# A change to a kernel

A Trainium2 kernel in Tile. Each change is traced through the code before it is run; then its result is given, and at the end why.

## The inputs

From the reference program:

~~~python
D_MODEL = 1024
BATCH = 1
SEQ = 256
DEPTH = 2
HEAD_DIM = 64
D_MIX = D_MODEL
GROUP_W = D_MIX // 4
N_HEADS_A = GROUP_W // HEAD_DIM
N_HEADS_B = GROUP_W // HEAD_DIM
N_GROUPS_C = 4
N_GROUPS_D = 4
MOBA_BLOCK = 256
MOBA_TOPK = 3
QBLOCK = 128
ROPE_THETA = 500000.0
ROPE_DIM = HEAD_DIM // 4
SGU_CHUNK = 128
POOL_WINDOWS = (2, 4, 8, 16)
D_FF = 2816
CONV_WIDTH = 3
DN_ALPHA = (2 * DEPTH) ** 0.25
DN_BETA = (8 * DEPTH) ** -0.25
LN_EPS = 1e-5
IN_SIZES = (GROUP_W, GROUP_W, GROUP_W, GROUP_W, GROUP_W, GROUP_W, N_HEADS_B, GROUP_W, GROUP_W, GROUP_W)
IN_SPLITS = tuple(int(s) for s in np.cumsum(IN_SIZES)[:-1])
N_IN = int(sum(IN_SIZES))
CHUNK = 64
DN_HEADS = 8
DN_DK = 128
DN_DV = 128
DN_WIDTH = DN_HEADS * DN_DK
CONV_K = 4
SA_HEADS = 8
SA_HD = 128
SA_WIDTH = SA_HEADS * SA_HD
IDX_HEADS = 8
IDX_HD = 64
TOPK_MAX = 256
Q_BLOCK = 128
XA_HEADS = 4
XA_HD = 256
XA_WIDTH = XA_HEADS * XA_HD
N_MEM = 256
ROPE_DIV = 4
D_FF_2 = ((8 * D_MODEL // 3 + 255) // 256) * 256
def setup_inputs(seed=0):
    out = dict(first_inputs(seed))
    for name, value in second_inputs(seed + 1).items():
        if name != "x":
            out[name + "_2"] = value
    return out
def setup_inputs(seed=0):
    import zlib
    import numpy as np
    out = dict(_drawn_inputs(seed))
    spreads = {}
    factors = {'b_forget': 33.104,
     'sgu_ln_g': 3.576,
     'sgu_ln_b': 5.495,
     'norm_mem_2': 8.0,
     'dn_norm_2': 14.483,
     'norm_final_2': 8.074,
     'norm_ffn_2': 5.857}
    for name, (base, spread) in spreads.items():
        noise = np.random.default_rng([zlib.crc32(name.encode()), seed]).standard_normal(out[name].shape)
        drawn = base * np.exp(spread * noise) if base else spread * noise
        out[name] = __import__('jax').numpy.asarray(drawn.astype(out[name].dtype))
    for name, factor in factors.items():
        out[name] = (out[name] * factor).astype(out[name].dtype)
    return out
~~~

## The kernel

This version passes the check below. Parts that the changes do not touch are left out, as marked.

~~~python
import math
from collections import deque
from contextlib import ExitStack
import numpy as np
import concourse.bass as bass
import concourse.tile as tile
from concourse import mybir
from concourse._compat import with_exitstack
F32 = mybir.dt.float32
F32R = mybir.dt.float32r
I32 = mybir.dt.int32
AF = mybir.ActivationFunctionType
# ... lines 13 to 17 left out
D = 1024
S = 256
KT = 8
DFF = 2816
# ... lines 22 to 24 left out
DQ, DK, DV, DZ, DB, DA = 0, 1024, 2048, 3072, 4096, 4104
SQ, SK, SV, IQ, IK, IW, XQ, GL = 4112, 5136, 6160, 7184, 7696, 7760, 7768, 8792
def _host_consts():
    f = np.float32
    i = np.arange(128)
    ident = np.eye(128, dtype=f)
# ... lines 31 to 69 left out
class Fut:
    def __init__(self):
        self.at = None
        self.val = None
# ... lines 74 to 80 left out
class Order:
# ... lines 82 to 93 left out
    def spawn(self, gen, prio=1):
        def go():
            self.seq += 1
            self.procs.append(Proc(gen, prio, self.seq))
        self.later(go)
# ... lines 99 to 105 left out
    def set(self, f, val=True, extra=0.0):
        p = self.cur
        def go():
            f.at, f.val = max(p.last, self.now) + self.LAT + extra, val
        self.later(go)
    def give(self, name, n=1, extra=0.0):
        p = self.cur
        def go():
            self.tok[name].extend([max(p.last, self.now) + self.LAT + extra] * n)
        self.later(go)
# ... lines 116 to 157 left out
    def run(self):
        while self.procs:
# ... lines 160 to 204 left out
            end = s + cost
# ... lines 206 to 216 left out
class Eng:
    def __init__(self, o, eng, kind):
        self._o, self._e, self._k = o, eng, kind
    def __getattr__(self, name):
        f = getattr(self._e, name)
        o, kind = self._o, self._k
        def call(out, *a, rkeys=None, wkeys=None, **k):
            ins = [x for x in list(a) + [v for q, v in k.items() if q != "accum_out"] if hasattr(x, "tensor")]
            n = _size(out)
            if name in ("tensor_reduce", "bn_stats", "max"):
                n = _size(ins[0])
            ps = out.tensor.name in o.psum or any(x.tensor.name in o.psum for x in ins)
            reads = rkeys if rkeys is not None else [x.tensor.name for x in ins]
            writes = wkeys if wkeys is not None else [out.tensor.name]
            if k.get("accum_out") is not None:
                writes = writes + [k["accum_out"].tensor.name]
            if kind == "V":
                rate = 1.92e3 if name in ("tensor_copy", "tensor_scalar") and not ps else 0.96e3
                o.op("dve", 0.069 + n / rate * (8 if name == "reciprocal" else 1), reads, writes, lambda: f(out, *a, **k))
            else:
                base = (0.052 if ps else 0.094) + n / 1.2e3
                tb = TABLES.get(a[1]) if name == "activation" else None
                def cost():
                    if tb and tb != o.table:
                        o.table = tb
                        return base + 1.28
                    return base
                o.op("act", cost, reads, writes, lambda: f(out, *a, **k))
        return call
class Ten:
# ... lines 247 to 256 left out
    def transpose(self, out, in_, ident):
        self._o.op("pe", 0.109, [in_.tensor.name], [out.tensor.name], lambda: self._e.transpose(out, in_, ident))
@with_exitstack
def stack_kernel(ctx: ExitStack, tc: tile.TileContext, A: dict, out: bass.AP, dbg=None):
    nc = tc.nc
    o = Order()
    V, SC, PE, GP = Eng(o, nc.vector, "V"), Eng(o, nc.scalar, "S"), Ten(o, nc.tensor), nc.gpsimd
    def pool(name, bufs, **k):
        return ctx.enter_context(tc.tile_pool(name=name, bufs=bufs, **k))
    const = pool("const", 1)
    wraw = pool("wraw", NRAW)
    wsp = pool("wsp", NHL)
    ps = pool("ps", 8, space=PSUM)
    dram = pool("dram", 1, space=DRAM)
    s2 = pool("s2", NS)
    small = pool("small", 2)
    ctx.enter_context(tc.manual_schedule())
    def show(name, t, ap):
        if dbg is not None and name in dbg:
            store(dbg[name][:, t], ap)
    def bank():
        t_ = ps.tile([128, 512], F32, tag="ps", name="ps")
        o.psum.add(t_.tensor.name)
        return t_
    o.new_bank = bank
    o.tok = {"ps": [0.0] * 8, "s2": [0.0] * NS, "raw": [0.0] * NRAW, "hl": [0.0] * NHL}
    ONE = ("ps", 1)
    def slot(shape, name, dt=F32):
        return s2.tile(shape, dt, tag="s2", name=name)
    def S2(n):
        return ("s2", n)
    def r32(ap):
        return ap.bitcast(F32)
    def load(eng, dst, src, us=3.0):
        key = dst.tensor.name
        def go():
            eng.dma_start(dst, src)
            o.ready[key] = max(o.ready.get(key, 0.0), o.now + us)
        o.later(go)
    def store(dst, src):
        o.later(lambda: nc.sync.dma_start(dst, src))
    ident = const.tile([128, 128], F32, name="ident")
    load(nc.sync, ident, A["c_id"])
    xres = [const.tile([128, D], F32, name=f"xres{t}") for t in range(2)]
    load(nc.sync, xres[0], A["x"][0, 0:128, :], 4.0)
# ... lines 302 to 304 left out
    lm = const.tile([128, 7, 128], I32, name="lm")
# ... lines 306 to 308 left out
    def pack(name, ap, per):
        n = 1
        for d in ap.shape:
            n *= d
        flat = bass.AP(tensor=ap.tensor, offset=ap.offset, ap=[[128, n // 128], [1, 128]])
        for i in range(n // 128 // per):
            pcols[f"{name}{i}"] = row[0] + i * per
        spans.append((row[0], flat))
        row[0] += n // 128
    pack("pscale", A["pool_scale"], 2)
# ... lines 319 to 324 stand in the diff
    pack("c4", A["conv_w_2"], 24)
    pack("bg", A["b_gate_2"], 8)
    nslot = -(-row[0] // 128)
    pcol = const.tile([128, nslot, 128], F32, name="pcol")
    pcolf = pcol.rearrange("p a b -> p (a b)")
    def pc(name, i, n=1):
        a = pcols[name] + i
        return pcolf[:, a:a + n]
    def bcast(ap1, n, offset=0):
        return bass.AP(tensor=ap1.tensor, offset=ap1.offset + offset, ap=[[0, 128], [1, n]])
    def small_bc(name, ap1, n):
        t_ = const.tile([128, n], F32, name=name)
        load(GP, t_, bcast(ap1, n))
        return t_
# ... lines 339 to 341 left out
    bforg = small_bc("bforg", A["b_forget"], 8)
    def params():
        n = -(-nslot // 4)
        yield S2(n)
        prow = [slot([128, 4, 128], "prow") for _ in range(n)]
        V.memset(prow[-1], 0.0)
        for r0, ap2 in spans:
            m, done = ap2.shape[0], 0
            while done < m:
                s_, p_ = divmod(r0 + done, 128)
                k = min(m - done, 128 - p_)
                load(GP, prow[s_ // 4][p_:p_ + k, s_ % 4, :], ap2[done:done + k, :], 8.0)
                done += k
        for i in range(n):
            yield [prow[i]]
            k = min(4, nslot - 4 * i)
            p = yield ONE
            p = p.rearrange("p (a b) -> p a b", b=128)
            for j in range(k):
                PE.transpose(p[:, j, :], prow[i][:, j, :], ident)
# ... lines 362 to 364 left out
        o.give("s2", n)
    alog = small_bc("alog", A["a_log_2"], 16)
    dtb = small_bc("dtb", A["dt_bias_2"], 16)
    dnn = small_bc("dnn", A["dn_norm_2"], 256)
    load(GP, lm, A["c_lm"], 20.0)
    def rsqrt(y, v, n):
        t_ = small.tile([128, n], F32, tag=f"rs{n}", name="rs")
        V.tensor_scalar(t_.bitcast(I32), v.bitcast(I32), 1, None, op0=ALU.logical_shift_right)
        V.tensor_scalar(y.bitcast(I32), t_.bitcast(I32), -1.0, float(0x5F3759DF), op0=ALU.mult, op1=ALU.add)
        for _ in range(3):
# ... lines 375 to 380 stand in the diff
        d = small.tile([128, n], F32, tag=f"lp_d{n}", name="lp_d")
        m = small.tile([128, n], F32, tag=f"lp_m{n}", name="lp_m")
        SC.activation(a, x_, AF.Abs)
        SC.activation(a, a, AF.Exp, scale=-1.0)
        yield [a]
        V.tensor_scalar(u, a, 1.0, None, op0=ALU.add)
        V.tensor_scalar(d, u, -1.0, None, op0=ALU.add)
        V.tensor_scalar(m, d, 0.0, None, op0=ALU.is_equal)
        V.tensor_tensor(d, d, m, op=ALU.add)
# ... lines 390 to 392 left out
        V.tensor_tensor(u, u, a, op=ALU.mult)
        V.tensor_tensor(u, u, d, op=ALU.mult)
        V.tensor_tensor(m, m, a, op=ALU.mult)
        V.tensor_tensor(dst, u, m, op=ALU.add)
    def split(hi, lo, src):
        SC.copy(hi, src)
        V.tensor_tensor(lo, src, r32(hi), op=ALU.subtract)
    stream = []
    weights = []
    class W:
        def __init__(self, parts, kt, n):
            self.parts, self.kt, self.n = parts, kt, n
            self.raw, self.got = Fut(), Fut()
            weights.append(self)
    def wcols(ap, n=256):
        return W([(ap, 0, n)], KT, n)
    def wrows(ap):
        return W([(ap, 0, D)], 2, D)
    def loader():
        for i, w in enumerate(weights):
            yield ("raw", 1)
            if i == 1:
                load(nc.sync, xres[1], A["x"][0, 128:256, :], 8.0)
            if i == 2:
                load(nc.sync, cst, A["c_f32"], 13.0)
            w.t_raw = wraw.tile([128, w.kt, w.n], F32, tag="raw", name="raw")
# ... lines 419 to 422 left out
    class Split:
        def __init__(self):
            self.at = {"hi": 0, "lo": 0}
        def prio(self, which):
            return lambda: -0.5 if self.at[which] <= state["used"] + 1 else 0.7
        def run(self, which):
            for i, w in enumerate(weights):
                self.at[which] = i
                if which == "hi":
                    yield w.raw
                    yield ("hl", 1)
                    w.hi = wsp.tile([128, w.kt, w.n], F32R, tag="hi", name="whi")
                    w.lo = wsp.tile([128, w.kt, w.n], F32R, tag="lo", name="wlo")
                    w.name = w.hi.tensor.name
# ... lines 437 to 453 left out
    def sub(pair, k, ts=slice(None)):
        hi, lo = pair
        return hi[k // 2][:, k % 2, ts], lo[k // 2][:, k % 2, ts]
    def prod3(p, ah, al, bh, bl, first, last):
        PE.matmul(p, ah, bh, start=first, stop=False, dep=False)
        PE.matmul(p, ah, bl, start=False, stop=False, dep=False)
        PE.matmul(p, al, bh, start=False, stop=last, dep=False)
    class X:
        def __init__(self):
            self.f = [Fut(), Fut()]
            self.pair = None
        def new(self, name):
            self.pair = ([slot([128, 2, S], name + "h", F32R) for _ in range(4)],
                         [slot([128, 2, S], name + "l", F32R) for _ in range(4)])
            return self
    def upto(w, k):
        def f():
            t_ = 0.0
            for k0, key in getattr(w, "cuts", [(0, "")]):
                if k0 < k:
                    if key not in o.ready:
                        return None
                    t_ = max(t_, o.ready[key])
# ... lines 477 to 483 left out
    def run_fm(w, x, cb, m=256):
        p = yield ONE
        q = p.rearrange("p (f t) -> p f t", f=2)
        yield x.f
        using(w)
        for f in range(max(1, m // 128)):
            mm_ = min(128, m)
            for k0 in range(0, KT, 4):
                yield upto(w, k0 + 4)
                for k in range(k0, k0 + 4):
                    c = slice(f * 128, f * 128 + mm_)
                    xh, xl = sub(x.pair, k)
                    prod3(q[:mm_, f, :], w.hi[:, k, c], w.lo[:, k, c], xh, xl, k == 0, k == KT - 1)
        o.give("hl", 1)
        o.spawn(cb(q), 0)
# ... lines 499 to 504 left out
    def run_tm(ws, x, cbs):
        ps_ = []
        for w in ws:
            p = yield ONE
            ps_.append(p.rearrange("p (t n) -> p t n", t=2))
        for t in range(2):
            yield x.f[t]
            for w, p, cb in zip(ws, ps_, cbs):
                using(w)
                yield from half_tm(p[:, t, :], t, w, x)
                if t == 1:
                    o.give("hl", 1)
                    o.spawn(cb(p), 0)
    def run_tm_wide(w, x, cb):
        ps_ = []
        using(w)
        for t in range(2):
            p = yield ONE
            yield x.f[t]
            yield from half_tm(p[:, :w.n], t, w, x)
            ps_.append(p)
        o.give("hl", 1)
        o.spawn(cb(ps_), 0)
    class KAcc:
        def __init__(self, n):
            self.n, self.i, self.acc = n, 0, None
            self.f = [Fut(), Fut()]
    def run_k(ks, chunks):
        if ks.acc is None:
            b = yield ("ps", 4)
            ks.acc = [b[:2], b[2:]]
        base = ks.i
        ks.i += len(chunks)
        for t in range(2):
            for j, (w, hf) in enumerate(chunks):
                hi, lo = yield hf
                using(w)
                for k in range(2):
                    yield upto(w, k + 1)
                    a, b = hi[:, k, t * 128:t * 128 + 128], lo[:, k, t * 128:t * 128 + 128]
                    first, last = base + j == 0 and k == 0, base + j == ks.n - 1 and k == 1
                    for ph in range(3):
                        for h in range(2):
                            c = slice(h * 512, h * 512 + 512)
                            PE.matmul(ks.acc[t][h], b if ph == 2 else a, (w.lo if ph == 1 else w.hi)[:, k, c],
                                      start=first and ph == 0, stop=last and ph == 2, dep=False)
                if t == 1:
                    o.give("hl", 1)
                    o.give("s2", 2)
            if base + len(chunks) == ks.n:
                o.set(ks.f[t])
    def add(gen):
        stream.append(gen)
    def run_stream():
        for g in stream:
            yield from g
    def call(fn):
        fn()
        return
        yield
    def turn(src):
        yield [src]
        p = yield ONE
        p = p.rearrange("p (f t) -> p f t", f=2)
        for f in range(2):
            for t in range(2):
# ... lines 571 to 598 stand in the diff
        s1 = small.tile([128, 1], F32, tag="ss1", name="ss1")
        rs = small.tile([128, 1], F32, tag="rstd", name="rstd")
        for h in range(2):
# ... lines 602 to 618 stand in the diff
                load(nc.sync, mt[h], A["mem_2"][0, t * 128:t * 128 + 128, h * 512:h * 512 + 512], 6.0)
            yield mt
            xn = [slot([128, 512], "xn") for _ in range(2)]
            yield from rms_scale(xn, mt)
            for q in range(2):
                yield [xn[q]]
                p = yield ONE
                p = p.rearrange("p (k t) -> p k t", k=4)
                for k in range(4):
                    PE.transpose(p[:, k, :], xn[q][:, k * 128:k * 128 + 128], ident)
                yield [p]
# ... lines 630 to 652 stand in the diff
            if not filler:
                return
            l, u = filler.pop(0)
            def put(p, l=l, u=u):
                yield S2(1)
                yield [p]
                st = slot([128, 2, 256], "mst")
                SC.copy(st, p)
# ... lines 661 to 672 stand in the diff
        pi = small.tile([128, 2], I32, tag="posi", name="posi", bufs=1)
        for t in range(2):
            load(GP, pi[:, t:t + 1], A["positions_2"][0, t * 128:t * 128 + 128].rearrange("(p o) -> p o", o=1))
        pf = small.tile([128, 2], F32, tag="posf", name="posf", bufs=1)
        ang = small.tile([128, 2, 24], F32, tag="ang", name="ang", bufs=1)
        n_ = small.tile([128, 2, 24], F32, tag="angn", name="angn", bufs=1)
# ... lines 679 to 685 left out
        def parts(x_, k):
            o_, left = [], x_
            for _ in range(k):
                e = math.floor(math.log2(left))
                q = 2.0 ** (e - 5)
                c_ = math.floor(left / q) * q
                o_.append(c_)
                left -= c_
            return o_
        TWO_PI = 2 * math.pi
        for step, k in ((TWO_PI * 4096, 8), (TWO_PI, 8)):
            V.tensor_scalar(n_, ang, float(np.float32(1.0 / step)), magic, op0=ALU.mult, op1=ALU.add)
# ... lines 698 to 700 left out
        pif = float(np.float32(math.pi))
        V.tensor_scalar(n_, ang, pif, None, op0=ALU.is_gt)
        V.scalar_tensor_tensor(ang, n_, -TWO_PI, ang, op0=ALU.mult, op1=ALU.add)
        V.tensor_scalar(n_, ang, -pif, None, op0=ALU.is_lt)
        V.scalar_tensor_tensor(ang, n_, TWO_PI, ang, op0=ALU.mult, op1=ALU.add)
        yield [ang]
        SC.activation(sn, ang, AF.Sin)
        SC.activation(hs, ang, AF.Sin, scale=0.5)
        yield [hs]
        V.tensor_tensor(hs, hs, hs, op=ALU.mult)
# ... lines 711 to 717 left out
    def rope(x_, tab, nh, half):
# ... lines 719 to 721 left out
        def tb(lo, hi):
            return tab[:, :, None, lo:hi].to_broadcast([128, 2, nh, hi - lo])
# ... lines 724 to 727 left out
    def acq(n):
        yield S2(n)
    def hold(f, own=True):
        def cb(p):
            if own:
                yield S2(1)
            yield [p]
            t_ = slot([128, 2, 256], "hold")
            SC.copy(t_, p)
            o.give("ps")
            o.set(f, t_)
        return cb
    def roped(f, tab, nh, half, own=True):
        def cb(p):
            yield S2(2 if own else 1)
            yield [p]
            s_ = slot([128, 2, 256], "rp")
            SC.copy(s_, p)
            o.give("ps")
            yield [s_]
            rope(s_.rearrange("p t (h d) -> p t h d", h=nh), tab, nh, half)
            p2 = yield from turn(s_)
            t_ = slot([128, 2, S], "rpT")
            SC.copy(t_, p2)
            o.give("ps")
            o.give("s2", 1)
            o.set(f, t_)
        return cb
    def attn2(scores, addm, scale, v_of, put):
        Pt = [slot([128, 2, 128], "P0"), slot([128, 2, 256], "P1")]
        for t in range(2):
# ... lines 759 to 762 left out
            p = yield ONE
# ... lines 764 to 767 left out
            V.scalar_tensor_tensor(P_, p, scale, addm(t), op0=ALU.mult, op1=ALU.add)
# ... lines 769 to 771 left out
            for i in range(2):
                SC.activation(P_[:, i, :], P_[:, i, :], AF.Exp, bias=nm[:, i:i + 1], accum_out=sm[:, i:i + 1])
# ... lines 774 to 777 left out
        for i in range(2):
            yield [Pt[1]]
            p = yield ONE
            PE.transpose(p[:, 0:128], Pt[0][:, i, :], ident)
            PE.transpose(p[:, 128:256], Pt[1][:, i, 0:128], ident)
            PE.transpose(p[:, 256:384], Pt[1][:, i, 128:256], ident)
            yield [p]
            pT = slot([128, 384], "pT")
            SC.copy(pT, p[:, 0:384])
            o.give("ps")
            yield [pT]
# ... lines 789 to 798 stand in the diff
                gb.append(t_)
        if x is not None:
# ... lines 801 to 807 stand in the diff
            for h in range(2):
                V.scalar_tensor_tensor(s_[h], xres[t][:, h * 512:h * 512 + 512], ALPHA, ks.acc[t][h], op0=ALU.mult, op1=ALU.add)
                V.bn_stats(st[:, h, :], s_[h])
# ... lines 811 to 838 stand in the diff
            for h in range(2):
                c = slice(h * 512, h * 512 + 512)
                V.tensor_tensor(xres[t][:, c], xres[t][:, c], ks.acc[t][h], op=ALU.add)
            o.give("ps", 2)
            o.set(f[t])
            show(name, t, xres[t])
    def first_block(l, xT, x_next):
        win = A["w_in"][l]
        pw = small.tile([128, 2, 64], F32, tag="pw", name="pw", bufs=2)
        spill = small.tile([128, 4, 16], F32, tag="spill", name="spill", bufs=1)
        yT = [Fut() for _ in range(4)]
        def new_y():
            return slot([128, 2, S], "yh", F32R), slot([128, 2, S], "yl", F32R)
        def small_attn(fq, fk, fv, addm, q, nfree):
# ... lines 853 to 855 left out
            yield S2(2)
            y = new_y()
            for par in range(2):
                add_ = (yield from addm(par)) if addm else None
                yield S2(4)
                b = yield ONE
# ... lines 862 to 865 left out
                def put(i):
                    return yp[r, i, :]
                    yield
                def am(t):
# ... lines 870 to 872 left out
                    return m[:, None, :].to_broadcast([128, 2, 128 * (t + 1)])
                yield from attn2(scores, am, 0.125, lambda k, i: v_[:, k, (2 * i + par) * 64:(2 * i + par) * 64 + 64], put)
                yield [yp]
                split(y[0][r], y[1][r], yp[r])
                o.give("ps")
                o.give("s2", 4 + (2 if addm else 0))
            o.give("s2", nfree)
            o.set(yT[q], y)
        fb = [Fut() for _ in range(3)]
        gates = {}
        def b_v(ps_):
            yield S2(1)
            yield ps_
            vb = slot([128, 2, 260], "vb")
            for t in range(2):
                SC.copy(vb[:, t, :], ps_[t][:, :260])
            o.give("ps", 2)
            o.set(fb[2], vb)
# ... lines 891 to 896 left out
            yield from log1pexp(lp, flf, 8)
# ... lines 898 to 988 left out
        def c_u(p):
# ... lines 990 to 1001 left out
            for g in range(4):
                V.scalar_tensor_tensor(gu[:, :, g * 64:g * 64 + 64], pm[:, g], pc(f"sgub{l}", g), gu[:, :, g * 64:g * 64 + 64],
                                       op0=ALU.add, op1=ALU.mult)
            o.give("ps")
            p2 = yield from turn(gu)
            y = new_y()
            split(y[0], y[1], p2)
            o.give("ps")
            o.give("s2", 3)
            o.set(yT[2], y)
        f_band = Fut()
        def bands():
            yield S2(2)
            band = slot([128, 4, 128], "band")
            load(GP, band, A["c_band"][0:128])
            band1 = slot([128, 4, 128], "band1")
            load(GP, band1, A["c_band"][128:256])
            load(GP, spill, A["c_spill"])
            load(GP, pw, A["pool_w"][l].rearrange("(a b) c d -> (b c) a d", b=2))
            o.set(f_band, (band, band1))
        def d_p(p):
            yield S2(4)
            yield [p]
            dp = slot([128, 2, 256], "dp")
            SC.copy(dp, p)
# ... lines 1027 to 1029 left out
            b = yield ONE
            pp = b.rearrange("p (f t) -> p f t", f=2)
            for g in range(4):
                q = pp[(g % 2) * 64:(g % 2) * 64 + 64, g // 2, :]
# ... lines 1034 to 1037 left out
            yield [pp]
            pld = slot([128, 2, 256], "pld")
            SC.copy(pld, pp)
            o.give("ps")
            yield [pld]
            b = yield ONE
            pp = b.rearrange("p (f t) -> p f t", f=2)
            for g in range(4):
                r = slice((g % 2) * 64, (g % 2) * 64 + 64)
                PE.matmul(pp[r, g // 2, :], pw[r, g // 2, :], pld[r, g // 2, :], start=True, stop=True)
            yield [pp]
            V.tensor_tensor(pld, pp, pc(f"pscale{l}", 0, 2)[:, :, None].to_broadcast([128, 2, 256]), op=ALU.mult)
            o.give("ps")
            y = new_y()
            split(y[0], y[1], pld)
            o.give("s2", 4)
            o.set(yT[3], y)
        add(call(lambda: (o.spawn(sgu_w(), 4), o.spawn(bands(), 4))))
        if l == 0:
            add(call(lambda: (o.spawn(params(), 4), o.spawn(mem_norm(), 5))))
        add(run_tm([wcols(win[:, 1796:2052])], xT, [c_v]))
        add(run_tm([wcols(win[:, 1540:1796])], xT, [c_u]))
        add(run_tm([wcols(win[:, 2052:2308])], xT, [d_p]))
# ... lines 1061 to 1066 stand in the diff
        ch = [(wrows(wo[c * 256:c * 256 + 256, :]), yT[c]) for c in (0, 1, 2, 3)]
        add(run_k(ks1, ch[0:1]))
# ... lines 1069 to 1076 stand in the diff
        hs = [Fut() for _ in range(11)]
# ... lines 1078 to 1085 stand in the diff
                    SC.activation(c_[:, f, :], p[:, f, :], AF.Identity, bias=pc(f"cb{l}", ft), scale=pc(f"cw{3 * l + 2}", ft))
                    for j, sh in ((1, 1), (0, 2)):
                        V.scalar_tensor_tensor(c_[:, f, sh:], p[:, f, :S - sh], pc(f"cw{3 * l + j}", ft), c_[:, f, sh:],
                                               op0=ALU.mult, op1=ALU.add)
                o.give("ps")
                cvs[i, s_] = c_
                if s_ == 0:
                    yield [c_]
                    SC.activation(c_, c_, AF.Silu)
                    return
                yield S2(2)
                g = cvs[i, 0]
                V.tensor_tensor(g, g, c_, op=ALU.mult)
                h = slot([128, 2, S], "hh", F32R), slot([128, 2, S], "hl", F32R)
                split(h[0], h[1], g)
                o.give("s2", 2)
                o.set(hs[i], h)
            return cb
# ... lines 1104 to 1119 stand in the diff
        add(call(lambda: o.spawn(norm_in(f_in, f"nmix{l}", hT), 0)))
        nt = small.tile([128, 2, 88], F32, tag="nt", name="nt", bufs=1)
        beta = small.tile([128, 2, 8], F32, tag="beta", name="beta", bufs=1)
        ga = small.tile([128, 2, 8], F32, tag="ga", name="ga", bufs=1)
        gc = small.tile([128, 2, 8], F32, tag="gc", name="gc", bufs=1)
        egl = small.tile([128, 8], F32, tag="egl", name="egl", bufs=1)
        eg1 = small.tile([128, 8], F32, tag="eg1", name="eg1", bufs=1)
        f_nt, f_g, f_z = Fut(), Fut(), Fut()
        def narrow(p):
            yield S2(1)
            yield [p]
            nf = slot([128, S], "nf")
            SC.copy(nf[:88, :], p[:88, 0, :])
            o.give("ps")
            yield [nf]
            p = yield ONE
            for t in range(2):
                PE.transpose(p[:, t * 88:t * 88 + 88], nf[:88, t * 128:t * 128 + 128], ident[:88, :88])
# ... lines 1138 to 1140 left out
            o.give("s2", 1)
            o.set(f_nt)
# ... lines 1143 to 1148 left out
            yield from log1pexp(lp, gaf, 16)
# ... lines 1150 to 1156 left out
            p = yield ONE
# ... lines 1158 to 1162 left out
            V.tensor_tensor(egl, p[:, 16:24], gc[:, 0, :], op=ALU.subtract)
# ... lines 1164 to 1167 left out
            o.set(f_g)
        fiq = [Fut(), Fut()]
        f_mask = Fut()
        def index():
            yield f_nt
            iw = small.tile([128, 2, 8], F32, tag="iw", name="iw", bufs=1)
            V.tensor_scalar(iw, nt[:, :, 80:88], float(8 ** -0.5 * 64 ** -0.5), None, op0=ALU.mult)
            ik = small.tile([128, 2, 2, 64], F32, tag="ik", name="ik", bufs=1)
            ikT = small.tile([128, S], F32, tag="ikT", name="ikT", bufs=1)
# ... lines 1177 to 1224 left out
        odT.pair = ([None] * 4, [None] * 4)
# ... lines 1226 to 1247 left out
        def delta(g, fk, fq, fv, fz):
            ts = [slice(0, 128), slice(128, 256)]
# ... lines 1250 to 1455 left out
        def delta_units(g):
            fk, fq, fv, fz = Fut(), Fut(), Fut(), Fut()
            dst, vdst, gate_z, proc, vals = delta(g, fk, fq, fv, fz)
            for base, d, f in ((DK, dst(0), fk), (DQ, dst(1), fq), (DV, vdst, fv)):
                c0 = base + g * 256
# ... lines 1461 to 1463 left out
            c0 = DZ + g * 256
            add(run_tm([wcols(win[:, c0:c0 + 256])], hT, [gate_z]))
        osX = X()
        osX.pair = ([None] * 4, [None] * 4)
        f_os = [Fut() for _ in range(4)]
        def sel(g, fk, fq, fv):
# ... lines 1470 to 1477 left out
            def put(i):
# ... lines 1479 to 1491 left out
        def sel_units(g):
            fk, fq, fv = Fut(), Fut(), Fut()
            for base, f in ((SK, fk), (SQ, fq)):
                c0 = base + g * 256
                add(run_tm([wcols(win[:, c0:c0 + 256])], hT, [roped(f, rope2[:, :, 0:64], 2, 16, False)]))
            c0 = SV + g * 256
# ... lines 1498 to 1500 left out
        oxX.pair = ([None] * 4, [None] * 4)
        f_ox = [Fut() for _ in range(4)]
        def mematt(h, fq):
            mk = slot([128, 2, S], "mk")
            mv = slot([128, 2, 256], "mv")
# ... lines 1506 to 1546 left out
        def branch(i, ox, fs, first, f_m=None):
            for u in range(4):
                fg = Fut()
                def gate(p, u=u, fg=fg):
                    yield S2(1)
                    yield [p]
                    gt = slot([128, 2, S], "gt")
                    for f in range(2):
                        SC.activation(gt[:, f, :], p[:, f, :], AF.Sigmoid, bias=pc(f"bg{3 * l + i}", 2 * u + f))
                    o.give("ps")
                    o.set(fg, gt)
                def merge(p, u=u, fg=fg):
                    gt = yield fg
                    if first:
                        yield S2(1)
                        mg[u] = slot([128, 2, S], "mg")
# ... lines 1563 to 1569 left out
                    o.give("s2", 1)
                    if f_m:
                        yield S2(2)
                        m_ = slot([128, 2, S], "mh", F32R), slot([128, 2, S], "ml", F32R)
                        split(m_[0], m_[1], mg[u])
                        o.give("s2", 1)
                        o.set(f_m[u], m_)
                c0 = GL + i * D + u * 256
                add(run_fm(wcols(win[:, c0:c0 + 256]), hT, gate))
                ox.f = fs
                add(run_fm(wcols(A["w_branch_2"][l, i, :, u * 256:u * 256 + 256]), ox, merge))
                if f_m and u >= 1:
                    if u < 3:
                        add(run_k(ks, [(wrows(A["w_out_2"][l, (u - 1) * 256:u * 256, :]), f_m[u - 1])]))
            add(call(lambda: o.give("s2", 8)))
        wi = [wcols(win[:, IQ + u * 256:IQ + u * 256 + 256]) for u in range(2)]
        add(acq(8))
        add(run_tm(wi, hT, [roped(fiq[u], rope2[:, :, 64:96], 4, 8, False) for u in range(2)]))
        wn = W([(win[:, DB:DB + 16], 0, 16), (win[:, IK:IK + 72], 16, 72)], KT, 88)
        add(run_fm(wn, hT, narrow, 88))
        add(call(lambda: o.spawn(index(), 0.8)))
        plan = PLAN
        for kind, g in plan:
# ... lines 1593 to 1595 left out
            elif kind == "s":
                add(acq(9))
                sel_units(g)
            else:
                add(acq(6))
                fq = Fut()
                c0 = XQ + g * 256
                add(run_fm(wcols(win[:, c0:c0 + 256]), hT, hold(fq, False)))
                add(call(lambda g=g, fq=fq: o.spawn(mematt(g, fq), 0.6)))
        ks = KAcc(4)
        f_m = [Fut() for _ in range(4)]
        branch(1, osX, f_os, True)
# ... lines 1608 to 1619 stand in the diff
        acts = {}
        def act_g(i):
            def cb(p):
                yield S2(1)
                yield [p]
                c_ = slot([128, 2, S], "cv")
# ... lines 1626 to 1629 left out
        def act_u(i):
            def cb(p):
                yield S2(2)
# ... lines 1633 to 1636 left out
                src = c_
                if i == 0:
                    src = yield from turn(c_)
                h = slot([128, 2, S], "hh", F32R), slot([128, 2, S], "hl", F32R)
                split(h[0], h[1], src)
                if i == 0:
                    o.give("ps")
                o.give("s2", 1)
                o.set(hs[i], h)
            return cb
        def down(*ii):
            add(run_k(ks2, [(wrows(wfo[i * 256:i * 256 + 256, :]), hs[i]) for i in ii]))
        for i in range(11):
            wg = wcols(wfi[:, i * 256:i * 256 + 256])
            wu = wcols(wfi[:, DFF + i * 256:DFF + i * 256 + 256])
            if i == 0:
                add(run_tm([wg, wu], hT2, [act_g(i), act_u(i)]))
            else:
                add(run_fm(wg, hT2, act_g(i)))
                add(run_fm(wu, hT2, act_u(i)))
# ... lines 1657 to 1664 stand in the diff
        xT0.new("xT")
        yield [ident]
        for t in range(2):
            yield xres[t:t + 1]
            yield from to_fm(xT0, halves(t), t)
    def finish(f):
        yield S2(6)
        nf_t = [slot([128, 512], "nfin") for _ in range(2)]
        for h in range(2):
            load(GP, nf_t[h], bcast(A["norm_final_2"], 512, h * 512))
        for t in range(2):
            yield f[t]
            xn = [slot([128, 512], "xn") for _ in range(2)]
            yield from rms_scale(xn, halves(t))
            for h in range(2):
                V.tensor_tensor(xn[h], xn[h], nf_t[h], op=ALU.mult)
                store(out[0, t * 128:t * 128 + 128, h * 512:h * 512 + 512], xn[h])
# ... lines 1682 to 1688 stand in the diff
    o.spawn(start(), -1)
    sp_ = Split()
    o.spawn(sp_.run("hi"), sp_.prio("hi"))
    o.spawn(sp_.run("lo"), sp_.prio("lo"))
    o.spawn(run_stream(), 9)
# ... lines 1694 to 1700 stand in the diff
        'w_in_2', 'b_gate_2', 'conv_w_2', 'a_log_2', 'dt_bias_2', 'dn_norm_2', 'w_mem_kv_2', 'w_branch_2', 'w_out_2',
        'norm_ffn_2', 'w_ffn_in_2', 'w_ffn_out_2', 'norm_final_2']
_OUTS = [((1, 256, 1024), 'float32')]
def kernel(**inputs):
    import concourse.bacc as _bacc
    from concourse.bass_utils import run_bass_kernel_spmd as _run
# ... lines 1707 to 1709 left out
    given.update(_host_consts())
# ... lines 1711 to 1720 left out
~~~

## The check

Each version is built for the chip and then run in the instruction-level simulator with its race detector on. The run must end, and the outputs must be finite and agree with the reference within bounds. A version can fail by a data race, a semaphore race, a deadlock, NaN or inf, wrong values, a read of memory that it has not written, or a refusal by the build. The simulator fills memory that was never written with NaN and refuses most reads of bytes that still belong to an earlier tile. Tile gives a tile its slot at its first write; tiles of one tag take their slots in the order in which the code first writes them, while other ready work may be reordered; a deadlock over slots is found when the kernel is built. The race detector takes semaphore waits and drains, with what follows from them, as order. Queue order serves between TensorE's matmuls and transposes, except in the row-tile case below; on another engine it does not order a compute instruction's write after an earlier compute instruction's read, whatever the distance. It also counts as data races, when nothing orders them, two engines on one PSUM bank and 32-partition quadrant, reads included; two matmuls from different row tiles of one tiling mode into one bank and quadrant; and two Pool instructions in which different Q7 cores both read or both write the same 16 partitions, the cores being counted from each operand's start partition. A wait on an engine's compute instruction covers its earlier compute instructions. Most reads of SBUF or PSUM bytes last written under another tensor's name are refused, padding included.

## Change 1, to the kernel above

~~~diff
--- before.py
+++ after.py
@@ -319,6 +319,8 @@
     pack("sgub", A["sgu_b"], 4)
     pack("cw", A["conv_w"], 44)
     pack("cb", A["conv_b"], 44)
+    for n in ("ln1_g", "ln1_b", "ln2_g", "ln2_b"):
+        pack(n, A[n], 8)
     pack("nmem", A["norm_mem_2"], 8)
     pack("nmix", A["norm_mix_2"], 8)
     pack("nffn", A["norm_ffn_2"], 8)
@@ -375,6 +377,17 @@
             V.tensor_tensor(t_, y, y, op=ALU.mult)
             V.scalar_tensor_tensor(t_, t_, -0.5, v, op0=ALU.mult, op1=ALU.mult)
             V.scalar_tensor_tensor(y, t_, 1.5, y, op0=ALU.add, op1=ALU.mult)
+    def rsqrt1(y, v, scale, eps):
+        vs = small.tile([128, 4], F32, tag="rsv", name="rsv")
+        t_ = small.tile([128, 1], F32, tag="rs1", name="rs")
+        V.tensor_scalar(vs[:, 0:1], v, scale, eps, op0=ALU.mult, op1=ALU.add)
+        V.tensor_scalar(t_.bitcast(I32), vs[:, 0:1].bitcast(I32), 1, None, op0=ALU.logical_shift_right)
+        for i, c in enumerate((64.0, 16.0, 4.0)):
+            V.tensor_scalar(vs[:, i + 1:i + 2], vs[:, 0:1], c, None, op0=ALU.mult)
+        V.tensor_scalar(y.bitcast(I32), t_.bitcast(I32), -1.0, float(0x5F3759DF - 3 * 2 ** 23 - 2 ** 31), op0=ALU.mult, op1=ALU.add)
+        for i in range(3):
+            V.scalar_tensor_tensor(t_, y, vs[:, i + 1:i + 2], y, op0=ALU.mult, op1=ALU.mult)
+            V.scalar_tensor_tensor(y, t_, -3.0, y, op0=ALU.add, op1=ALU.mult)
     def log1pexp(dst, x_, n):
         a = small.tile([128, n], F32, tag=f"lp_a{n}", name="lp_a")
         u = small.tile([128, n], F32, tag=f"lp_u{n}", name="lp_u")
@@ -571,28 +584,36 @@
                 PE.transpose(p[:, f, t * 128:t * 128 + 128], src[:, t, f * 128:f * 128 + 128], ident)
         yield [p]
         return p
-    def to_fm(x, xn, t, gain=None):
+    def to_fm(x, xn, t, gain=None, bias=None, tmp=None):
         hi, lo = x.pair
         ts = slice(t * 128, t * 128 + 128)
-        fs = []
-        for q in range(4):
+        for q in range(0, 4, 2):
             yield [xn[q // 2]]
-            if q % 2 == 0:
-                p = yield ONE
-                p = p.rearrange("p (k t) -> p k t", k=4)
-            for k in range(2):
-                c = ((2 * q + k) % 4) * 128
-                PE.transpose(p[:, 2 * (q % 2) + k, :], xn[q // 2][:, c:c + 128], ident)
-            if q % 2:
-                yield [p]
-                for i in range(2):
-                    qq, pp = q - 1 + i, p[:, 2 * i:2 * i + 2, :]
-                    if gain is not None:
-                        f = small.tile([128, 2, 128], F32, tag="gain", name="f")
-                        V.tensor_tensor(f, pp, gain[:, 2 * qq:2 * qq + 2, None].to_broadcast([128, 2, 128]), op=ALU.mult)
-                        pp = f
-                    split(hi[qq][:, :, ts], lo[qq][:, :, ts], pp)
-                o.give("ps")
+            p = yield ONE
+            p = p.rearrange("p (k t) -> p k t", k=4)
+            for k in range(4):
+                PE.transpose(p[:, k, :], xn[q // 2][:, k * 128:k * 128 + 128], ident)
+            yield [p]
+            src = p
+            if gain is not None:
+                src = (xn[q // 2] if tmp is None else tmp).rearrange("p (k t) -> p k t", k=4)
+                for k in range(4):
+                    g, b = gain[:, 2 * q + k:2 * q + k + 1], 0.0 if bias is None else bias[:, 2 * q + k:2 * q + k + 1]
+                    if k % 2 == 0:
+                        if bias is None:
+                            SC.activation(src[:, k, :], p[:, k, :], AF.Copy, scale=g)
+                        else:
+                            SC.activation(src[:, k, :], p[:, k, :], AF.Identity, scale=g, bias=b)
+                    elif bias is None:
+                        V.tensor_scalar(src[:, k, :], p[:, k, :], g, None, op0=ALU.mult)
+                    else:
+                        V.tensor_scalar(src[:, k, :], p[:, k, :], g, b, op0=ALU.mult, op1=ALU.add)
+                yield [src]
+            for i in range(2):
+                SC.copy(hi[q + i][:, :, ts], src[:, 2 * i:2 * i + 2, :])
+            for i in range(2):
+                V.tensor_tensor(lo[q + i][:, :, ts], src[:, 2 * i:2 * i + 2, :], r32(hi[q + i][:, :, ts]), op=ALU.subtract)
+            o.give("ps")
         o.set(x.f[t])
     def rms_scale(dst, src):
         ss = small.tile([128, 2], F32, tag="ss", name="ss")
@@ -602,17 +623,17 @@
             SC.activation(dst[h], src[h], AF.Square, accum_out=ss[:, h:h + 1])
         yield [ss]
         V.tensor_tensor(s1, ss[:, 0:1], ss[:, 1:2], op=ALU.add)
-        V.tensor_scalar(s1, s1, 1.0 / D, 1e-6, op0=ALU.mult, op1=ALU.add)
-        rsqrt(rs, s1, 1)
+        rsqrt1(rs, s1, 1.0 / D, 1e-6)
+        yield [rs]
         SC.activation(dst[0], src[0], AF.Copy, scale=rs)
         V.tensor_scalar(dst[1], src[1], rs, None, op0=ALU.mult)
     def halves(t):
         return [xres[t][:, h * 512:h * 512 + 512] for h in range(2)]
-    mnT = []
+    mnT_d = [dram.tile([128, 2, S], F32, name=f"mnT{q}") for q in range(4)]
     f_mnT = Fut()
     def mem_norm():
         yield S2(8)
-        mnT.extend(slot([128, 2, S], "mnT") for _ in range(4))
+        mnT = [slot([128, 2, S], "mnT") for _ in range(4)]
         for t in range(2):
             mt = [slot([128, 512], "mt") for _ in range(2)]
             for h in range(2):
@@ -630,23 +651,34 @@
                 for i in range(2):
                     V.tensor_copy(mnT[2 * q + i][:, :, t * 128:t * 128 + 128], p[:, 2 * i:2 * i + 2, :])
                 o.give("ps")
-        o.give("s2", 4)
-        o.set(f_mnT)
-    memx = [X(), X()]
-    def mem_x(l):
+        yield mnT
+        for q in range(4):
+            store(mnT_d[q], mnT[q])
+        o.give("s2", 8, 3.0)
+        o.set(f_mnT, True, 3.0)
+    def mem_x(l, x):
         yield f_mnT
         yield [pcol]
-        yield S2(9)
-        memx[l].new("memx")
+        yield S2(12)
+        x.new("memx")
+        f = [slot([128, 2, S], "f") for _ in range(4)]
         for q in range(4):
-            f = slot([128, 2, S], "f")
-            V.tensor_tensor(f, mnT[q], pc(f"nmem{l}", 2 * q, 2)[:, :, None].to_broadcast([128, 2, S]), op=ALU.mult)
-            split(memx[l].pair[0][q], memx[l].pair[1][q], f)
-        o.give("s2", 1)
+            load(nc.sync, f[q], mnT_d[q], 4.0)
+        for q in range(4):
+            yield [f[q]]
+            V.tensor_tensor(f[q], f[q], pc(f"nmem{l}", 2 * q, 2)[:, :, None].to_broadcast([128, 2, S]), op=ALU.mult)
+            split(x.pair[0][q], x.pair[1][q], f[q])
+            o.give("s2", 1)
         for t in range(2):
-            o.set(memx[l].f[t])
-        if l == 1:
-            o.give("s2", 4)
+            o.set(x.f[t])
+    mx = {"l": None}
+    def prep(l):
+        x = X()
+        mx.update(l=l, x=x)
+        add(call(lambda: o.spawn(mem_x(l, x), 3)))
+    def drop():
+        mx["l"] = None
+        add(call(lambda: o.give("s2", 8)))
     mkv_d = [[dram.tile([128, 2, 2, 256], F32, name=f"mkv{l}{h}") for h in range(4)] for l in range(L)]
     def fill(n):
         for _ in range(n):
@@ -661,12 +693,12 @@
                 o.give("ps")
                 store(mkv_d[l][u % 4][:, u // 4], st)
                 o.give("s2", 1, 2.0)
-                if u == 7:
-                    o.give("s2", 8)
+            if l != mx["l"]:
+                prep(l)
             w = wcols(A["w_mem_kv_2"][l, :, u * 256:u * 256 + 256])
-            if u == 0:
-                add(call(lambda l=l: o.spawn(mem_x(l), 3)))
-            add(run_fm(w, memx[l], put) if u < 4 else run_tm([w], memx[l], [put]))
+            add(run_fm(w, mx["x"], put) if u < 4 else run_tm([w], mx["x"], [put]))
+            if u == 7:
+                drop()
     filler = [(l, u) for l in range(L) for u in range(8)]
     rope2 = const.tile([128, 2, 96], F32, name="rope2")
     def rope_tables():
@@ -789,10 +821,10 @@
             q = yield from put(i)
             PE.matmul(q, v_of(0, i), pT[:, 0:256], start=True, stop=False)
             PE.matmul(q[:, 128:256], v_of(1, i), pT[:, 256:384], start=False, stop=True)
-    def layer_norm(ks, g_ap, b_ap, x, name):
+    def layer_norm(ks, g, b, l, x, name):
         yield S2(8)
         gb = []
-        for ap in (g_ap, b_ap):
+        for ap in (A[g][l], A[b][l]):
             for h in range(2):
                 t_ = slot([128, 512], "lngb")
                 load(GP, t_, bcast(ap, 512, h * 512))
@@ -801,7 +833,8 @@
             yield ks.f[0]
             yield S2(8)
             x.new("xT")
-        for t in range(2):
+        left = [0, 1]
+        def part(t):
             yield ks.f[t]
             s_ = [slot([128, 512], "xs") for _ in range(2)]
             st = small.tile([128, 2, 6], F32, tag="bst", name="bst")
@@ -811,28 +844,49 @@
             o.give("ps", 2)
             mv = small.tile([128, 2], F32, tag="mv", name="mv")
             V.bn_aggr(mv, st)
-            V.tensor_scalar(mv[:, 1:2], mv[:, 1:2], 1e-5, None, op0=ALU.add)
             rs = small.tile([128, 1], F32, tag="rstd", name="rstd")
-            rsqrt(rs, mv[:, 1:2], 1)
+            rsqrt1(rs, mv[:, 1:2], 1.0, 1e-5)
+            if x is None:
+                for h in range(2):
+                    V.scalar_tensor_tensor(s_[h], s_[h], mv[:, 0:1], gb[h], op0=ALU.subtract, op1=ALU.mult)
+                    V.scalar_tensor_tensor(halves(t)[h], s_[h], rs, gb[2 + h], op0=ALU.mult, op1=ALU.add)
+                end(t)
+                return
+            nb = small.tile([128, 1], F32, tag="nb", name="nb")
+            V.scalar_tensor_tensor(nb, mv[:, 0:1], -1.0, rs, op0=ALU.mult, op1=ALU.mult)
+            yield [nb]
+            SC.activation(s_[0], s_[0], AF.Identity, scale=rs, bias=nb)
+            V.tensor_scalar(s_[1], s_[1], mv[:, 0:1], rs, op0=ALU.subtract, op1=ALU.mult)
+            o.spawn(keep(t, s_), 3)
+            yield S2(1)
+            yield from to_fm(x, s_, t, pc(f"{g}{l}", 0, 8), pc(f"{b}{l}", 0, 8), slot([128, 512], "fm"))
+            o.give("s2", 1)
+        def keep(t, s_):
+            yield x.f[t]
             for h in range(2):
-                V.scalar_tensor_tensor(s_[h], s_[h], mv[:, 0:1], gb[h], op0=ALU.subtract, op1=ALU.mult)
-                V.scalar_tensor_tensor(halves(t)[h], s_[h], rs, gb[2 + h], op0=ALU.mult, op1=ALU.add)
+                V.tensor_tensor(s_[h], s_[h], gb[h], op=ALU.mult)
+                V.tensor_tensor(halves(t)[h], s_[h], gb[2 + h], op=ALU.add)
+            end(t)
+        def end(t):
             show(name, t, xres[t])
-            if x is not None:
-                yield from to_fm(x, halves(t), t)
-        o.give("s2", 8)
-        o.set(f_x[name])
+            o.set(f_x[name][t])
+            left.remove(t)
+            o.give("s2", 2 if left else 6)
+        for t in range(2):
+            o.spawn(part(t), 0)
     f_x = {}
     def norm_in(fprev, gain, x):
         yield fprev[0]
         yield S2(12)
         x.new("hT")
-        for t in range(2):
+        def part(t):
             yield fprev[t]
             xn = [slot([128, 512], "xn") for _ in range(2)]
             yield from rms_scale(xn, halves(t))
             yield from to_fm(x, xn, t, pc(gain, 0, 8))
-        o.give("s2", 4)
+            o.give("s2", 2)
+        for t in range(2):
+            o.spawn(part(t), 0)
     def residual(ks, f, name):
         for t in range(2):
             yield ks.f[t]
@@ -1061,6 +1115,8 @@
         add(call(lambda: o.give("s2", 8)))
         if l == 0:
             add(call(lambda: o.spawn(rope_tables(), 4)))
+        if l == 0:
+            prep(0)
         fill(F_ATT)
         ks1 = KAcc(4)
         wo = A["w_o"][l]
@@ -1069,8 +1125,8 @@
         add(run_k(ks1, ch[1:2]))
         add(run_k(ks1, ch[2:4]))
         xT2 = X()
-        f_x[f"b1_ln1_{l}"] = Fut()
-        add(call(lambda: o.spawn(layer_norm(ks1, A["ln1_g"][l], A["ln1_b"][l], xT2, f"b1_ln1_{l}"), 0)))
+        f_x[f"b1_ln1_{l}"] = [Fut(), Fut()]
+        add(call(lambda: o.spawn(layer_norm(ks1, "ln1_g", "ln1_b", l, xT2, f"b1_ln1_{l}"), 0)))
         fill(F_LN1)
         wup, wdn = A["w_up"][l], A["w_down"][l]
         ks2 = KAcc(11)
@@ -1078,8 +1134,14 @@
         cvs = {}
         def conv3(i, s_):
             def cb(p):
-                yield S2(1)
+                yield S2(1 if i else 2)
                 yield [p]
+                if i == 0:
+                    ct = slot([128, 2, S], "ct")
+                    SC.copy(ct, p)
+                    o.give("ps")
+                    p = yield from turn(ct)
+                    o.give("s2", 1)
                 c_ = slot([128, 2, S], "cv")
                 for f in range(2):
                     ft = s_ * 22 + 2 * i + f
@@ -1104,16 +1166,19 @@
         def down(*ii):
             add(run_k(ks2, [(wrows(wdn[i * 256:i * 256 + 256, :]), hs[i]) for i in ii]))
         for i in range(11):
-            for s_ in range(2):
-                c0 = s_ * DFF + i * 256
-                add(run_fm(wcols(wup[:, c0:c0 + 256]), xT2, conv3(i, s_)))
+            wgu = [wcols(wup[:, c0:c0 + 256]) for c0 in (i * 256, DFF + i * 256)]
+            if i == 0:
+                add(run_tm(wgu, xT2, [conv3(i, 0), conv3(i, 1)]))
+            else:
+                for s_ in range(2):
+                    add(run_fm(wgu[s_], xT2, conv3(i, s_)))
             if i >= 2:
                 down(i - 2)
         add(call(lambda: o.give("s2", 8)))
         down(9, 10)
-        f_x[f"b1_{l}"] = Fut()
-        add(call(lambda: o.spawn(layer_norm(ks2, A["ln2_g"][l], A["ln2_b"][l], x_next, f"b1_{l}"), 0)))
-        fill(F_LN2 if l == 0 else 16)
+        f_x[f"b1_{l}"] = [Fut(), Fut()]
+        add(call(lambda: o.spawn(layer_norm(ks2, "ln2_g", "ln2_b", l, x_next, f"b1_{l}"), 0)))
+        fill(F_LN2[l])
     def second_block(l, f_in, f_out):
         hT = X()
         win = A["w_in_2"][l]
@@ -1608,12 +1673,17 @@
         branch(2, oxX, f_ox, False)
         branch(0, odT, f_od, False, f_m)
         add(call(lambda: o.give("s2", 8)))
+        if l == 0:
+            prep(1)
         wo = A["w_out_2"][l]
         add(run_k(ks, [(wrows(wo[u * 256:u * 256 + 256, :]), f_m[u]) for u in (2, 3)]))
         f_mid = [Fut(), Fut()]
         add(call(lambda: o.spawn(residual(ks, f_mid, f"b2_mix_{l}"), 0)))
         hT2 = X()
         add(call(lambda: o.spawn(norm_in(f_mid, f"nffn{l}", hT2), 0)))
+        if l == 0:
+            fill(F_B2[0])
+            drop()
         wfi, wfo = A["w_ffn_in_2"][l], A["w_ffn_out_2"][l]
         ks2 = KAcc(11)
         hs = [Fut() for _ in range(11)]
@@ -1657,8 +1727,12 @@
             if i >= 2:
                 down(i - 2)
         add(call(lambda: o.give("s2", 8)))
+        if l == 0:
+            prep(1)
         down(9, 10)
         add(call(lambda: o.spawn(residual(ks2, f_out, f"b2_{l}"), 0)))
+        if l == 0:
+            fill(16)
     xT0, xT1 = X(), X()
     def start():
         yield S2(8)
@@ -1682,7 +1756,9 @@
     f_mid, f_end = [Fut(), Fut()], [Fut(), Fut()]
     first_block(0, xT0, xT1)
     first_block(1, xT1, None)
-    second_block(0, [f_x["b1_1"]] * 2, f_mid)
+    if mx["l"] == 1:
+        drop()
+    second_block(0, f_x["b1_1"], f_mid)
     second_block(1, f_mid, f_end)
     add(call(lambda: o.spawn(finish(f_end), 0)))
     o.spawn(loader(), -2)
@@ -1694,7 +1770,7 @@
     o.run()
     if dbg is not None:
         print("modelled", o.now, {k: len(v) for k, v in o.tok.items()})
-F_ATT, F_LN1, F_LN2 = 2, 3, 3
+F_ATT, F_LN1, F_LN2, F_B2 = 2, 1, (1, 3), (3, 3)
 PLAN = [("d", 0), ("s", 0), ("d", 1), ("s", 1), ("x", 0), ("d", 2), ("s", 2), ("x", 1), ("d", 3), ("s", 3), ("x", 2), ("x", 3)]
 _INS = ['x', 'w_in', 'b_forget', 'sgu_ln_g', 'sgu_ln_b', 'sgu_w', 'sgu_b', 'pool_w', 'pool_scale', 'w_o', 'ln1_g', 'ln1_b',
         'w_up', 'conv_w', 'conv_b', 'w_down', 'ln2_g', 'ln2_b', 'mem_2', 'positions_2', 'norm_mix_2', 'norm_mem_2',
~~~

### Trace

Step 1. Hunks in order.
- `pack` adds four vectors to `pcol`.
- `rsqrt1` is new, with tags `rsv` [128,4] and `rs1` [128,1].
- `to_fm` is rewritten: one bank per two q, gain and bias per 128-column chunk, and an in-place or `tmp` result.
- `rms_scale` uses `rsqrt1` and gains `yield [rs]`.
- `mem_norm` stores `mnT` to DRAM tiles `mnT_d`. `mem_x` loads it back with 12 tokens. `prep` and `drop` manage its life, and `fill` uses them.
- `layer_norm` and `norm_in` become per-half processes; `keep` and `end` are new, and `f_x` holds lists.
- `conv3` at i = 0 goes through `run_tm` and `turn`.
- The fill counts and `prep`/`drop` sites in both blocks change.

Step 2. `pack`. Each array is (2,1024), so 16 rows, 64 in all. The printed packs come to: pscale 4, sgub 8, cw 264, cb 88, three norms 48, c4 192, bg 48, together 652 rows. 652/128 gives `nslot` 6, and 716/128 also gives 6. So `prow` stays two slots, and `V.memset(prow[-1], 0.0)` still covers the partial one. `pcols` gets `ln1_g0` and `ln1_g1`, which match `pc(f"{g}{l}", 0, 8)`.

Step 3. `rsqrt1`: does the magic number overflow int32? 1597463007 − 25165824 − 2147483648 = −575186465. For v = 1 the shifted bits are 532676608, giving −1107863073, inside int32. The most negative case subtracts under 2^30 and stays above −2^31. The pattern has the sign bit set and an exponent 3 lower, so y = −r/8. Trip 0: t = 64·v·y² ≈ 1, y = (1−3)·(−r/8) = r/4. Trip 1: 16·v·r²/16 = 1, y = −r/2. Trip 2: 4·v·r²/4 = 1, y = r. Each trip is a Newton step times −2, and three of them match the old count. The rounding of the large fp32 sum is about 64 units of the integer, harmless in a seed. All columns of `vs` are written before they are read.

Step 4. `to_fm` indices. q = 0 uses xn[0], chunks 0..3; q = 2 uses xn[1], chunks 4..7 through `2 * q + k`. `hi[q + i]` takes src 2i:2i+2, which is feature chunk 2(q+i). Correct. One fp32 bank holds 4·128 columns. ScalarE and VectorE read that bank in alternation. The tracker serialises any same-bank pair of engines within a tensor, so no collision remains. Without gain, the copies and subtracts reading `p` fall under the same rule.

Step 5. In-place `src = xn[q // 2]` in `norm_in`: the transposes read xn before its overwrite, and those are tracked tile accesses. In `layer_norm`, `tmp` is a separate slot, so `s_` survives for `keep`. Its reuse at q = 2 follows tracked reads. The pointer scalars are fp32 [128,1] columns, two of one dtype, which is legal.

Step 6. Could `small` tags with two buffers now deadlock, because `rs` is held across a yield? The users of `rstd` are the LN halves, `norm_in` halves, `mem_norm` and `finish`. `mem_norm` ends before LN1: `prep(0)` and `fill(2)` precede ks1, and `run_fm` waits `x.f`, which needs `f_mnT`. Two LN halves make two holders. At the block border `norm_in` part 0 can meet LN part 1, again two; its part 1 waits for LN `end(1)`. `ss` has two holders in `norm_in`, and `nb` and `mv` two in LN. This closes.

Step 7. Slot tokens. LN takes 8 (4 gb, 4 `s_`), returns 2 then 6. The pair's 8 go with x, and `fm` takes and returns 1. `norm_in` takes 12, returns 2 + 2, keeps 8. `mem_x` takes 12, returns 1 four times, and `drop` returns 8. `mem_norm` takes 8 and returns 8. During LN with fills the new need is 8 + 8 + 1 + 8 = 25, where the old had 16 + 8 + 4 = 28. In block B 12 + 12 = 24. `NS` is left out, but the demand at the LN peak falls.

Step 8. Filler order. Block 0: (0,0),(0,1) attention, (0,2) LN1, (0,3) LN2. Block 1: (0,4),(0,5), (0,6), then three: (0,7) with `drop`, then `prep(1)`, (1,0),(1,1). The outer test `mx["l"] == 1` drops. Second block 0: `prep(1)`, (1,2),(1,3),(1,4), `drop`; later `prep(1)`, (1,5)..(1,7) with `drop` at u = 7. Every prep has one drop, and all 16 units are stored before layer 1 reads them. Weights are created in the order they are streamed.

Step 9. DRAM round trip: `store(mnT_d[q], mnT[q])` precedes `o.set(f_mnT, True, 3.0)`, and `mem_x` yields on it before `load(nc.sync, f[q], mnT_d[q], 4.0)`. Queue order would not suffice for DMA, but these are Tile DRAM tiles, so the read waits for the write. The distinct names follow the `mkv` pattern of bufs 1 tiles.

Step 10. Is `xres` late through `keep`? The next LN reads `xres[t]` a whole FFN or attention later. `keep` needs only `x.f[t]` and priority 3 and holds two vector operations per half. For the last LN (`x is None`) xres is written directly and `f_x` is set afterwards.

Step 11. `pcol` before LN use: `mem_x` has `yield [pcol]`, and the first fills wait on it, ahead of ks1.

Step 12. `conv3` at i = 0. `run_tm` gives [t, n]; `ct` and `turn` give [f, t], the layout the shifts need. Tokens: 2 taken, 1 returned, cv stays; s_ = 1 takes 2 more and the existing `o.give("s2", 2)` matches. Could `V.tensor_tensor(g, g, c_...)` be emitted before the Silu of s_ = 0, or before `cvs[0, 0]` exists? Both callbacks start together at priority 0, s_ = 0 first. Its `cvs` entry is set before its own yield. s_ = 1 must run its own copy, turn, and four shifted VectorE operations behind those of s_ = 0, whose Silu needs only `yield [c_]`. The scheduler body is left out, so this rests on modelled time, with about a microsecond of vector work between.

Step 13. Weighing. Arithmetic, indices, token balance and filler order all close. The riskiest access is the in-place multiply on `cvs[0, 0]` against the Silu. The line favouring it is `yield [c_]` right before the Silu, while s_ = 1 still has its convolution to issue. Token ordering with the unseen `NS` is the second risk. A pass is forecast.

Verdict before the run: it passes the check (chance of passing: 80 in 100).

### Result

The version passed the check.

## Why change 1 passed

A near version deadlocked:

~~~text
DeadlockException: Deadlock detected!
Tile raw_1945 (needed by I-1946, InstDMACopy from kernel.py::434) is waiting for a slot of tag 'raw' (without tag= or offset=, a tile's tag is its name) of pool 'wraw' (bufs=3); all of that tag's slots are held by raw_1640, raw_1721, raw_1737.
Tile fm_1775 (needed by I-1776, InstActivation from kernel.py::244) is waiting for a slot of tag 'fm' (without tag= or offset=, a tile's tag is its name) of pool 'fm_tmp' (bufs=1); all of that tag's slots are held by fm_1763.
If the tiles on a line above must be live at the same time, raise bufs= for their tag or give some of them another tag.
  line 1792, in kernel: with tile.TileContext(nc) as tc:
~~~

From that version to this one:

~~~diff
--- before.py
+++ after.py
@@ -270,5 +270,4 @@
     dram = pool("dram", 1, space=DRAM)
     s2 = pool("s2", NS)
-    fm_tmp = pool("fm_tmp", 1)
     small = pool("small", 2)
     ctx.enter_context(tc.manual_schedule())
@@ -586,5 +585,5 @@
         yield [p]
         return p
-    def to_fm(x, xn, t, gain=None, bias=None):
+    def to_fm(x, xn, t, gain=None, bias=None, tmp=None):
         hi, lo = x.pair
         ts = slice(t * 128, t * 128 + 128)
@@ -598,5 +597,5 @@
             src = p
             if gain is not None:
-                src = fm_tmp.tile([128, 4, 128], F32, tag="fm", name="fm")
+                src = (xn[q // 2] if tmp is None else tmp).rearrange("p (k t) -> p k t", k=4)
                 for k in range(4):
                     g, b = gain[:, 2 * q + k:2 * q + k + 1], 0.0 if bias is None else bias[:, 2 * q + k:2 * q + k + 1]
@@ -860,5 +859,7 @@
             V.tensor_scalar(s_[1], s_[1], mv[:, 0:1], rs, op0=ALU.subtract, op1=ALU.mult)
             o.spawn(keep(t, s_), 3)
-            yield from to_fm(x, s_, t, pc(f"{g}{l}", 0, 8), pc(f"{b}{l}", 0, 8))
+            yield S2(1)
+            yield from to_fm(x, s_, t, pc(f"{g}{l}", 0, 8), pc(f"{b}{l}", 0, 8), slot([128, 512], "fm"))
+            o.give("s2", 1)
         def keep(t, s_):
             yield x.f[t]
~~~

The easiest place to break was the scratch tile of `to_fm`. `layer_norm` now spawns `part(0)` and `part(1)` together, and `to_fm` yields at `yield [src]` between writing the scratch and reading it. The other half can be emitted there.

In the near version the scratch was `fm_tmp.tile(...)` from a pool with `bufs=1`, and no token counted it. The message shows `fm_1775`, needed by the activation `I-1776`, waiting for the slot held by `fm_1763`. Likely the waiting activation belonged to the other half and stood on the ScalarE queue ahead of the `SC.copy(hi...)` that reads `fm_1763`. The slot then could never be freed. The `raw_1945` line is likely a consequence: weight buffers stay held by work behind the jam.

Here `yield S2(1)` makes each half wait for a counted slot before `slot([128, 512], "fm")` is created, and `o.give("s2", 1)` follows its last reader. Within one half, q = 0 and q = 2 reuse one tile, so no new slot is requested. `norm_in` and its gain pass write back into `xn[q // 2]`, whose slots are already counted. The slot rule is the message's own; the token protocol is in the code.

On a chip. No chip run of this version is shown, and a pass in the simulator leaves that open.

The trace in hindsight. The forecast was right, but the trace never tested the spot that the near version broke. Step 5 saw that "`tmp` is a separate slot" and asked only about data, not about two halves holding scratch at once. Step 7 came closest with "`fm` takes and returns 1".

Step 7 is false in "8 + 8 + 1 + 8 = 25": two parts can each hold one `fm`, so that sum becomes 8 + 8 + 2 + 8 = 26, still under the old 28.

Steps 2, 3 and 8 recount correctly: 652 and 716 rows both give 6, the seed signs end at y = r, and four preps meet four drops. Step 12 is false in "Both callbacks start together": `run_tm` reaches `o.spawn(cb(p), 0)` for s_ = 0 before it issues the second half of the weight of s_ = 1, so that callback is spawned earlier, which only helps its Silu. Otherwise step 12 rested on the left-out scheduler and on modelled time, step 7 on the unseen `NS`. The result settles both for the simulator.

To carry over. When a sequential loop is split into concurrently spawned processes, check every tile that is live across a yield: where the engines' order is fixed, as by `manual_schedule` here, and another process's first write of the tag can stand on a queue ahead of the tile's reader, a buffer for each process that can hold one at once, or a token taken before its first write and given back after its last reader, prevents that deadlock.
